# A change to a kernel

A Trainium2 kernel in Tile for eight cores. Each change is traced through the code before it is run; then its result is given, and at the end why.

## The inputs

From the reference program:

~~~python
D_MODEL = 1024
BATCH = 1
SEQ = 2048
DEPTH = 1
D_MIX = D_MODEL
D_POOL = D_MIX // 2
POOL_WINDOWS = (2, 4, 8, 16)
N_POOL_GROUPS = len(POOL_WINDOWS)
POOL_GROUP = D_POOL // N_POOL_GROUPS
D_CONV = D_MIX - D_POOL
CONV_WIDTH = 3
D_PROJ = D_POOL + 3 * D_CONV
N_EXPERTS = 16
N_EXPERT_GROUPS = 4
EXPERTS_PER_GROUP = N_EXPERTS // N_EXPERT_GROUPS
TOP_K = 2
D_EXPERT = D_MODEL // 2
EXPERT_BLOCK = 128
ALPHA = float((2 * DEPTH) ** 0.25)
BETA = float((8 * DEPTH) ** -0.25)
LN_EPS = 1e-5
kernel_name = "hybrid_pool_conv_grouped_moe_deepnorm"
_drawn_inputs = setup_float32
def setup_float32(seed: int = 0) -> dict:
    key = jax.random.key(0)
    ks = jax.random.split(key, 20)
    f32 = jnp.float32
    nrm = lambda k, shape: jax.random.normal(k, shape, f32)
    return {
        "x": nrm(ks[0], (BATCH, SEQ, D_MODEL)),
        "ln_in_g": 1.0 + 0.02 * nrm(ks[1], (D_MODEL,)),
        "ln_in_b": 0.02 * nrm(ks[2], (D_MODEL,)),
        "w_in": nrm(ks[3], (DEPTH, D_MODEL, D_PROJ)) * D_MODEL ** -0.5,
        "pool_w": nrm(ks[4], (DEPTH, N_POOL_GROUPS, POOL_GROUP, POOL_GROUP)) * POOL_GROUP ** -0.5,
        "pool_scale": 1.0 + 0.1 * nrm(ks[5], (DEPTH, D_POOL)),
        "conv_w": nrm(ks[6], (DEPTH, CONV_WIDTH, D_CONV)) * CONV_WIDTH ** -0.5,
        "conv_b": 0.02 * nrm(ks[7], (DEPTH, D_CONV)),
        "w_out": nrm(ks[8], (DEPTH, D_MIX, D_MODEL)) * (D_MIX ** -0.5 * BETA),
        "ln1_g": 1.0 + 0.02 * nrm(ks[9], (DEPTH, D_MODEL)),
        "ln1_b": 0.02 * nrm(ks[10], (DEPTH, D_MODEL)),
        "w_router": nrm(ks[11], (D_MODEL, N_EXPERTS)) * D_MODEL ** -0.5,
        "router_bias": 0.01 * nrm(ks[12], (N_EXPERTS,)),
        "exp_w1": nrm(ks[13], (DEPTH, N_EXPERTS, D_MODEL, D_EXPERT)) * D_MODEL ** -0.5,
        "exp_w3": nrm(ks[14], (DEPTH, N_EXPERTS, D_MODEL, D_EXPERT)) * D_MODEL ** -0.5,
        "exp_w2": nrm(ks[15], (DEPTH, N_EXPERTS, D_EXPERT, D_MODEL)) * (D_EXPERT ** -0.5 * BETA),
        "ln2_g": 1.0 + 0.02 * nrm(ks[16], (DEPTH, D_MODEL)),
        "ln2_b": 0.02 * nrm(ks[17], (DEPTH, D_MODEL)),
    }
def setup_float32(seed=0):
    import zlib
    import numpy as np
    out = dict(_drawn_inputs(seed))
    spreads = {}
    factors = {}
    for name, (base, spread) in spreads.items():
        noise = np.random.default_rng([zlib.crc32(name.encode()), seed]).standard_normal(out[name].shape)
        drawn = base * np.exp(spread * noise) if base else spread * noise
        out[name] = __import__('jax').numpy.asarray(drawn.astype(out[name].dtype))
    for name, factor in factors.items():
        out[name] = (out[name] * factor).astype(out[name].dtype)
    return out
def setup_inputs():
    return {k: jnp.asarray(v).astype(jnp.bfloat16) for k, v in setup_float32(0).items()}
~~~

## The kernel

This version passes the check below.

~~~python
import contextlib
import numpy as np
import concourse.bass as bass
from concourse import mybir
from concourse.replica_groups import get_cc_xor_peer_info
BF = mybir.dt.bfloat16
F32 = mybir.dt.float32
I32 = mybir.dt.int32
ALU = mybir.AluOpType
ACT = mybir.ActivationFunctionType
AX = mybir.AxisListType
G8 = [list(range(8))]
P = 128
D = 1024
T = 256
H = 16
TH = T + H
C = 48
NB = C // 16
SW = 8 * C + 2
NE = 16
ALPHA = float(2 ** 0.25)
EPS = 1e-5
WINS = (2, 4, 8, 16)
RSQRT_MAGIC = 1597463007.0
def input_shard_spec():
    return {}
def core_table():
    tab = np.zeros((8, P, 65), np.float32)
    for c in range(8):
        tab[c, :, 64] = 0.0 if c == 0 else 1.0
        for g, w in enumerate(WINS):
            for i in range(16):
                n = min(i + 1, w) if c == 0 else w
                tab[c, :, g * 16 + i] = 1.0 / n
    return tab
def const_tables():
    ident = np.eye(P, dtype=np.float32)
    su = np.triu(np.ones((P, P), np.float32), 1)
    ones = np.ones((P, P), np.float32)
    iota1 = np.tile(np.arange(1, C + 1, dtype=np.float32), (P, 1))
    tri = np.zeros((4, 4), np.float32)
    for e in range(4):
        for o in range(4):
            tri[e, o] = 1.0 if o < e else 0.0
    tri = np.tile(tri.reshape(1, 16), (P, 1))
    gk = np.tile(np.array([4, 3, 2, 1], np.float32), (P, 1))
    bits = np.array([ALPHA], np.float32).view(np.uint32)
    hi = float((bits & np.uint32(0xFFFF0000)).view(np.float32)[0])
    return np.concatenate([ident, su, ones, iota1, tri, gk, ident * hi, ident * (ALPHA - hi)], axis=1).astype(np.float32)
def kernel(tc, ins, outs):
    nc = tc.nc
    V = nc.vector
    out = outs[0]
    NCON = 5 * P + C + 20
    ctab = nc.inline_tensor(core_table(), name="core_tab")
    ktab = nc.inline_tensor(const_tables(), name="const_tab")
    with contextlib.ExitStack() as st:
        pw = st.enter_context(tc.sbuf_pool(name="wts", bufs=1))
        pc = st.enter_context(tc.sbuf_pool(name="consts", bufs=1))
        pa = st.enter_context(tc.sbuf_pool(name="acts", bufs=1))
        sb3 = st.enter_context(tc.sbuf_pool(name="stage", bufs=3))
        wk = st.enter_context(tc.sbuf_pool(name="work", bufs=2))
        pp = st.enter_context(tc.psum_pool(name="ps", bufs=2))
        x = ins["x"]
        xb = pa.tile([P, 6, D], BF, name="xb", tag="xb")
        xt = xb[:, 0:2]
        xn = xb[:, 2:4]
        xh = xb[:H, 4]
        xnh = xb[:H, 5]
        vec0 = pc.tile([16, P], BF, name="vec0")
        nc.sync.dma_start(out=vec0[0:8, :], in_=ins["ln_in_g"][:].rearrange("(k p) -> k p", p=P))
        nc.sync.dma_start(out=vec0[8:16, :], in_=ins["ln_in_b"][:].rearrange("(k p) -> k p", p=P))
        pid = nc.sync.partition_id()
        con = pc.tile([P, NCON], BF, name="con")
        nc.gpsimd.dma_start(out=con[:], in_=ktab[:, :])
        vecs = pc.tile([36, P], BF, name="vecs")
        row = 0
        for nm, n in (("ln1_g", 8), ("ln1_b", 8), ("pool_scale", 4), ("conv_w", 12), ("conv_b", 4)):
            a = ins[nm]
            if nm == "conv_w":
                src = a[0].rearrange("w (k p) -> (w k) p", p=P)
            else:
                src = a[0].rearrange("(k p) -> k p", p=P)
            nc.gpsimd.dma_start(out=vecs[row:row + n, :], in_=src)
            row += n
        ident = con[:, 0:P]
        su = con[:, P:2 * P]
        ones = con[:, 2 * P:3 * P]
        iota1 = con[:, 3 * P:3 * P + C]
        tri = con[:, 3 * P + C:3 * P + C + 16]
        gk = con[:, 3 * P + C + 16:3 * P + C + 20]
        alpha_hi = con[:, 3 * P + C + 20:4 * P + C + 20]
        alpha_lo = con[:, 4 * P + C + 20:5 * P + C + 20]
        idf = pc.tile([P, P], F32, name="idf")
        nc.sync.dma_start(out=xh, in_=x[0, bass.ds(((pid + 7) % 8) * T + (T - H), H), :])
        nc.sync.dma_start(out=xt[:, 0, :], in_=x[0, bass.ds(pid * T, P), :])
        nc.sync.dma_start(out=xt[:, 1, :], in_=x[0, bass.ds(pid * T + P, P), :])
        tab = pc.tile([P, 65], F32, name="tab")
        nc.sync.dma_start(out=tab[:], in_=ctab[bass.ds(pid, 1), :, :].rearrange("o p f -> p (o f)"))
        win = pw.tile([P, 8, 2048], BF, name="win", tag="big")
        wsrc = ins["w_in"][0].rearrange("(k p) f -> p k f", p=P)
        poolw = pc.tile([P, 4, P], BF, name="poolw")
        for lo in (0, 1536, 1024, 512):
            nc.sync.dma_start(out=win[:, :, lo:lo + 512], in_=wsrc[:, :, lo:lo + 512])
            if lo == 0:
                nc.sync.dma_start(out=poolw[:], in_=ins["pool_w"][0].rearrange("g c d -> c g d"))
        bc = {}
        def load_bc(nm):
            t_ = pc.tile([P, D], BF, name="bc_" + nm, tag="bc", bufs=3)
            a = ins[nm]
            a = a[:] if nm.startswith("ln_in") else a[0]
            nc.sync.dma_start(out=t_[:], in_=a.partition_broadcast(P))
            bc[nm] = t_
        load_bc("ln_in_g")
        load_bc("ln_in_b")
        wout = pw.tile([P, 8, D], BF, name="wout", tag="wout")
        for lo in (0, 512):
            nc.sync.dma_start(out=wout[:, :, lo:lo + 512], in_=ins["w_out"][0].rearrange("(k p) f -> p k f", p=P)[:, :, lo:lo + 512])
        wr = pc.tile([P, 8, NE], BF, name="wr")
        nc.sync.dma_start(out=wr[:], in_=ins["w_router"].rearrange("(k p) e -> p k e", p=P))
        rb = pc.tile([P, NE], BF, name="rb")
        nc.sync.dma_start(out=rb[:], in_=ins["router_bias"][:].partition_broadcast(P))
        w1 = [pw.tile([P, 8, 512], BF, name=f"w1_{j}") for j in range(2)]
        w3 = [pw.tile([P, 8, 512], BF, name=f"w3_{j}") for j in range(2)]
        w2 = [pw.tile([P, 4, D], BF, name=f"w2_{j}") for j in range(2)]
        load_bc("ln1_g")
        for j in range(2):
            if j == 1:
                load_bc("ln1_b")
            e = pid * 2 + j
            nc.sync.dma_start(out=w1[j][:], in_=ins["exp_w1"][0, bass.ds(e, 1)].rearrange("o (k p) f -> p (o k) f", p=P))
            nc.sync.dma_start(out=w3[j][:], in_=ins["exp_w3"][0, bass.ds(e, 1)].rearrange("o (k p) f -> p (o k) f", p=P))
            nc.sync.dma_start(out=w2[j][:], in_=ins["exp_w2"][0, bass.ds(e, 1)].rearrange("o (k p) f -> p (o k) f", p=P))
        load_bc("ln2_g")
        load_bc("ln2_b")
        one1 = pc.tile([1, P], F32, name="one1")
        V.memset(one1[:], 1.0)
        warm = pc.tile([1, 2], F32, name="warm")
        nc.scalar.activation(warm[:, 0:1], one1[:, 0:1], ACT.Exp)
        V.tensor_copy(idf[:], ident)
        R = [pp.tile([P, 512], F32, name=f"R{i}", tag=f"R{i}", bufs=1) for i in range(4)]
        Q = [pp.tile([P, 512], F32, name=f"Q{i}", tag=f"Q{i}", bufs=1) for i in range(2)]
        cnt = {"R": 0, "Q": 0}
        def nextR(ring=4, base=0):
            key = "R%d%d" % (ring, base)
            cnt[key] = cnt.get(key, 0) + 1
            return R[base + (cnt[key] - 1) % ring]
        def nextQ():
            cnt["Q"] += 1
            return Q[(cnt["Q"] - 1) % 2]
        def rsqrt(rs, var):
            v = wk.tile([P, 1], F32, name="rv")
            y = wk.tile([P, 1], F32, name="ry")
            a = wk.tile([P, 1], F32, name="ra")
            V.tensor_scalar(v[:], var, EPS, 256.0, ALU.add, ALU.mult)
            V.tensor_scalar(y[:].bitcast(I32), v[:].bitcast(I32), -0.5, RSQRT_MAGIC, ALU.mult, ALU.add)
            V.scalar_tensor_tensor(a[:], y[:], v[:], y[:], ALU.mult, ALU.mult)
            V.scalar_tensor_tensor(y[:], a[:], -3.0, y[:], ALU.add, ALU.mult)
            V.scalar_tensor_tensor(a[:], y[:], v[:], y[:], ALU.mult, ALU.mult)
            V.scalar_tensor_tensor(rs, a[:], -12.0, y[:], ALU.add, ALU.mult)
        v0T = pc.tile([P, 16], F32, name="v0T")
        vT = pc.tile([P, 36], F32, name="vT")
        hT = pa.tile([P, 8, TH], BF, name="hT")
        hres = [sb3.tile([P, D], F32, name=f"hres{t}", tag="st") for t in range(2)]
        mvi = pc.tile([P, 3, 2], F32, name="mvi")
        rsi = pc.tile([P, 3], F32, name="rsi")
        nmi = pc.tile([P, 3], F32, name="nmi")
        V.memset(mvi[:], 1.0)
        tv0 = pp.tile([P, 16], BF, name="tv0", tag="sm", bufs=2)
        nc.tensor.transpose(tv0[:], vec0[:, :], con[:16, 0:16])
        V.tensor_copy(v0T[:], tv0[:])
        def warm_pe(bank, n):
            for i in range(n):
                nc.tensor.matmul(bank[:, 0:384], ident, con[:, 0:384], start=True, stop=True)
        warm_pe(R[3], 18)
        def stats_in(i):
            if i == 1:
                nc.scalar.activation(xnh, xh, ACT.Identity, scale=-1.0 / (32 * D), accum_out=mvi[:H, 1, 0:1])
                nc.scalar.activation(xnh, xh, ACT.Square, scale=1.0 / 32, bias=mvi[:H, 1, 0:1], accum_out=mvi[:H, 1, 1:2])
            else:
                src = xt[:, i // 2, :]
                s6 = wk.tile([P, 2, 6], F32, name="s6")
                for q in range(2):
                    V.bn_stats(s6[:, q, :], src[:, q * 512:(q + 1) * 512])
                V.bn_aggr(mvi[:, i, :], s6[:])
            rsqrt(rsi[:, i:i + 1], mvi[:, i, 1:2])
            V.scalar_tensor_tensor(nmi[:, i:i + 1], mvi[:, i, 0:1], 32.0 if i == 1 else -1.0, rsi[:, i:i + 1], ALU.mult, ALU.mult)
        def norm_in(i):
            src, dst, p, lo = ((xt[:, 0, :], xn[:, 0, :], P, H), (xh, xnh, H, 0), (xt[:, 1, :], xn[:, 1, :], P, H + P))[i]
            if i != 1:
                V.tensor_scalar(dst[:, 0:512], src[:, 0:512], mvi[:p, i, 0:1], rsi[:p, i:i + 1], ALU.subtract, ALU.mult)
            lo_ = 0 if i == 1 else 512
            nc.scalar.activation(dst[:, lo_:D], src[:, lo_:D], ACT.Identity, scale=rsi[:p, i:i + 1], bias=nmi[:p, i:i + 1])
            tp = pp.tile([P, 8, P], BF, name="tp", tag="sm", bufs=2)
            for k in range(8):
                nc.tensor.transpose(tp[:, k, 0:p], dst[:, k * P:(k + 1) * P], con[:p, 0:p])
            if i == 1:
                th_ = wk.tile([P, 8, H], F32, name="th_", bufs=1)
                V.tensor_tensor(th_[:], tp[:, :, 0:H], v0T[:, 0:8].unsqueeze(2).to_broadcast([P, 8, H]), ALU.mult)
                V.tensor_tensor(th_[:], th_[:], v0T[:, 8:16].unsqueeze(2).to_broadcast([P, 8, H]), ALU.add)
                V.tensor_scalar(hT[:, :, 0:H], th_[:], tab[:, 64:65], None, ALU.mult)
                return
            for k in range(8):
                o_ = hT[:, k, lo:lo + p]
                if k % 2 == 0:
                    V.tensor_scalar(o_, tp[:, k, 0:p], v0T[:, k:k + 1], v0T[:, 8 + k:9 + k], ALU.mult, ALU.add)
                else:
                    nc.scalar.activation(o_, tp[:, k, 0:p], ACT.Identity, scale=v0T[:, k:k + 1], bias=v0T[:, 8 + k:9 + k])
        def residual_in(t):
            i = 2 * t
            nc.gpsimd.tensor_scalar(hres[t][:], xt[:, t, :], mvi[:, i, 0:1], rsi[:, i:i + 1], ALU.subtract, ALU.mult)
            nc.gpsimd.tensor_tensor(hres[t][:], hres[t][:], bc["ln_in_g"][:], ALU.mult)
            nc.gpsimd.tensor_tensor(hres[t][:], hres[t][:], bc["ln_in_b"][:], ALU.add)
        stats_in(1)
        stats_in(0)
        norm_in(0)
        norm_in(1)
        stats_in(2)
        norm_in(2)
        tv = pp.tile([P, 36], BF, name="tv", tag="sm", bufs=2)
        nc.tensor.transpose(tv[:], vecs[:, :], con[:36, 0:36])
        V.tensor_copy(vT[:], tv[:])
        vS = [pa.tile([P, TH], F32, name=f"vS{g}") for g in range(4)]
        zS = [pa.tile([P, TH], F32, name=f"zS{g}") for g in range(4)]
        catT = [pa.tile([P, 8, P], BF, name=f"catT{t}") for t in range(2)]
        def span(t):
            return (0, H + P) if t == 0 else (H + P, TH)
        def proj(ct, lo, hi):
            ps = nextR(2, 0 if lo < P else 2)
            for k in range(8):
                nc.tensor.matmul(ps[:, 0:hi - lo], win[:, k, ct * P:(ct + 1) * P], hT[:, k, lo:hi], start=(k == 0), stop=(k == 7))
            return ps
        pls = {}
        def pool_group(t, g):
            lo, hi = span(t)
            ps = proj(g, lo, hi)
            nc.scalar.copy(vS[g][:, lo:hi], ps[:, 0:hi - lo])
            b0 = t * P
            v = vS[g][:, b0:b0 + H + P]
            cur = v
            W = H + P
            for l in range(g + 1):
                sh = 1 << l
                lo_ = 2 * sh - 1
                nx = wk.tile([P, W], F32, name=f"s{l % 2}")
                V.tensor_tensor(nx[:, lo_:W], cur[:, lo_:W], cur[:, lo_ - sh:W - sh], ALU.add)
                cur = nx
            pl = wk.tile([P, P], BF, name="pl", bufs=7)
            V.scalar_tensor_tensor(pl[:], cur[:, H:W], 1.0 / WINS[g], v[:, H:W], ALU.mult, ALU.subtract)
            if t == 0:
                tm = wk.tile([P, H], F32, name="tm")
                V.tensor_tensor(tm[:], cur[:, H:2 * H], tab[:, g * 16:(g + 1) * 16], ALU.mult)
                V.tensor_tensor(pl[:, 0:H], tm[:], v[:, H:2 * H], ALU.subtract)
            pls[t, g] = pl
        def pool_mix(t, g):
            mx = nextR(2, 2 * t)
            nc.tensor.matmul(mx[:, 0:P], poolw[:, g, :], pls[t, g][:], start=True, stop=True)
            nc.scalar.activation(catT[t][:, g, :], mx[:, 0:P], ACT.Identity, scale=vT[:, 16 + g:17 + g])
        def conv_u(t, j):
            lo, hi = span(t)
            pu = proj(12 + j, lo, hi)
            nc.scalar.copy(zS[j][:, lo:hi], pu[:, 0:hi - lo])
        def conv_z(t, j):
            lo, hi = span(t)
            pz = proj(8 + j, lo, hi)
            V.tensor_tensor(zS[j][:, lo:hi], zS[j][:, lo:hi], pz[:, 0:hi - lo], ALU.mult)
        def conv_out(t, j):
            c0 = H + t * P
            z = zS[j]
            y = wk.tile([P, P], F32, name="y")
            nc.scalar.activation(y[:], z[:, c0:c0 + P], ACT.Identity, scale=vT[:, 28 + j:29 + j], bias=vT[:, 32 + j:33 + j])
            V.scalar_tensor_tensor(y[:], z[:, c0 - 1:c0 + P - 1], vT[:, 24 + j:25 + j], y[:], ALU.mult, ALU.add)
            V.scalar_tensor_tensor(y[:], z[:, c0 - 2:c0 + P - 2], vT[:, 20 + j:21 + j], y[:], ALU.mult, ALU.add)
            pb = proj(4 + j, c0, c0 + P)
            V.tensor_tensor(catT[t][:, 4 + j, :], y[:], pb[:, 0:P], ALU.mult)
        def each(f, t):
            for j in range(4):
                f(t, j)
        g32 = pc.tile([P, 8, NE], F32, name="g32")
        nc.gpsimd.tensor_tensor(g32[:], wr[:], vT[:, 0:8].unsqueeze(2).to_broadcast([P, 8, NE]), ALU.mult)
        b1b = pc.tile([P, 8], BF, name="b1b")
        nc.gpsimd.tensor_copy(b1b[:], vT[:, 8:16])
        bwr = pc.tile([1, NE], F32, name="bwr")
        def router_bias():
            pbw = pp.tile([P, NE], F32, name="pbw", tag="sm", bufs=2)
            for k in range(8):
                nc.tensor.matmul(pbw[0:1, :], b1b[:, k:k + 1], wr[:, k, :], start=(k == 0), stop=(k == 7))
            V.tensor_copy(bwr[:], pbw[0:1, :])
        x1 = [pa.tile([P, D], BF, name=f"x1_{t}") for t in range(2)]
        h1 = x1
        gate = [pa.tile([P, NE], F32, name=f"gate{t}") for t in range(2)]
        PA = [[pa.tile([P, 8, C], BF, name=f"PA{t}{j}") for j in range(2)] for t in range(2)]
        CT = [[pa.tile([P, NB, P], BF, name=f"CT{t}{j}") for j in range(2)] for t in range(2)]
        RX = [[None, None], [None, None]]
        rr = [None, None]
        def ln_tail(halves):
            s6 = wk.tile([P, 2, 6], F32, name="s6")
            for hf in range(2):
                V.bn_stats(s6[:, hf, :], halves[hf])
            mv = wk.tile([P, 2], F32, name="mv")
            V.bn_aggr(mv[:], s6[:])
            rs = wk.tile([P, 1], F32, name="rs")
            rsqrt(rs[:], mv[:, 1:2])
            nm = wk.tile([P, 1], F32, name="nm")
            V.scalar_tensor_tensor(nm[:], mv[:, 0:1], -1.0, rs[:], ALU.mult, ALU.mult)
            return mv, rs, nm
        def out_proj(t):
            pms = []
            for hf in range(2):
                pm = nextQ()
                for k in range(8):
                    nc.tensor.matmul(pm[:], catT[t][:, k, :], wout[:, k, hf * 512:(hf + 1) * 512], start=(k == 0), stop=(k == 7))
                pms.append(pm)
            return pms
        def ln_1(t, pms):
            r = rr[t] = hres[t]
            for hf in range(2):
                sl = slice(hf * 512, (hf + 1) * 512)
                V.scalar_tensor_tensor(r[:, sl], hres[t][:, sl], ALPHA, pms[hf][:], ALU.mult, ALU.add)
            mv, rs, nm = ln_tail([r[:, 0:512], r[:, 512:D]])
            V.tensor_scalar(r[:, 0:512], r[:, 0:512], mv[:, 0:1], rs[:, :], ALU.subtract, ALU.mult)
            nc.scalar.activation(r[:, 512:D], r[:, 512:D], ACT.Identity, scale=rs[:, :], bias=nm[:, :])
            nc.gpsimd.tensor_tensor(h1[t][:], r[:], bc["ln1_g"][:], ALU.mult)
            nc.gpsimd.tensor_tensor(h1[t][:], h1[t][:], bc["ln1_b"][:], ALU.add)
        RS = [None, None]
        SX = {}
        def route_logits(t):
            x1T = wk.tile([P, 8, P], F32, name="x1T", tag="xo", bufs=1)
            for q in range(2):
                tx = pp.tile([P, 4, P], F32, name="tx", tag="sm", bufs=2)
                for k in range(4):
                    nc.tensor.transpose(tx[:, k, :], rr[t][:, (4 * q + k) * P:(4 * q + k + 1) * P], idf[:])
                if q == 0:
                    V.tensor_copy(x1T[:, 0:4], tx[:])
                else:
                    nc.scalar.copy(x1T[:, 4:8], tx[:])
            plg = pp.tile([P, NE], F32, name="plg", tag="sm", bufs=2)
            for k in range(8):
                nc.tensor.matmul(plg[:], x1T[:, k, :], g32[:, k, :], start=(k == 0), stop=False)
            nc.tensor.matmul(plg[:], one1[:, :], bwr[:, :], start=False, stop=True)
            rt = lambda shape, nm, dt=F32: wk.tile(shape, dt, name=nm, bufs=1)
            mx = rt([P, 1], "mx")
            V.tensor_reduce(mx[:], plg[:], AX.X, ALU.max, negate=True)
            ex = rt([P, NE], "ex")
            sm = rt([P, 1], "smx")
            nc.scalar.activation(ex[:], plg[:], ACT.Exp, bias=mx[:], accum_out=sm[:])
            V.reciprocal(sm[:], sm[:])
            pr = rt([P, NE], "pr")
            V.tensor_scalar(pr[:], ex[:], sm[:], None, ALU.mult)
            sel = rt([P, NE], "sel")
            V.tensor_tensor(sel[:], pr[:], rb[:], ALU.add)
            s4 = sel[:].rearrange("p (g e) -> p g e", e=4)
            pairs = rt([P, 4, 6], "pairs")
            V.tensor_tensor(pairs[:, :, 0:3], s4[:, :, 0:3], s4[:, :, 1:4], ALU.add)
            V.tensor_tensor(pairs[:, :, 3:5], s4[:, :, 0:2], s4[:, :, 2:4], ALU.add)
            V.tensor_tensor(pairs[:, :, 5:6], s4[:, :, 0:1], s4[:, :, 3:4], ALU.add)
            gs = rt([P, 4], "gs")
            V.tensor_reduce(gs[:], pairs[:], AX.X, ALU.max)
            oth = s4.unsqueeze(2).to_broadcast([P, 4, 4, 4])
            own = s4.unsqueeze(3).to_broadcast([P, 4, 4, 4])
            cmp = rt([P, 4, 4, 4], "cmp")
            V.tensor_tensor(cmp[:], oth, own, ALU.is_gt)
            ceq = rt([P, 4, 4, 4], "ceq")
            V.tensor_tensor(ceq[:], oth, own, ALU.is_equal)
            gm = rt([P, 1], "gm")
            V.tensor_reduce(gm[:], gs[:], AX.X, ALU.max)
            ceqf = ceq[:].rearrange("p g e o -> p g (e o)")
            V.tensor_tensor(ceqf, ceqf, tri.unsqueeze(1).to_broadcast([P, 4, 16]), ALU.mult)
            V.scalar_tensor_tensor(gs[:], gs[:], gm[:], gk, ALU.is_equal, ALU.mult)
            V.tensor_tensor(cmp[:], cmp[:], ceq[:], ALU.add)
            gm2 = rt([P, 1], "gm2")
            V.tensor_reduce(gm2[:], gs[:], AX.X, ALU.max)
            nb = rt([P, 4, 4], "nb")
            V.tensor_reduce(nb[:], cmp[:], AX.X, ALU.add)
            V.tensor_scalar(gs[:], gs[:], gm2[:], None, ALU.is_equal)
            mg = rt([P, 4, 4], "mg")
            V.tensor_scalar(mg[:], nb[:], 2.0, None, ALU.is_lt)
            M = rt([P, NE], "M", BF)
            V.tensor_tensor(M[:].rearrange("p (g e) -> p g e", e=4), mg[:], gs[:].unsqueeze(2).to_broadcast([P, 4, 4]), ALU.mult)
            RS[t] = pr, M
        def route_rank(t):
            pr, M = RS[t]
            rt = lambda shape, nm, dt=F32: wk.tile(shape, dt, name=nm, bufs=1)
            prk = pp.tile([P, 2, NE], F32, name="prk", tag="sm", bufs=2)
            nc.tensor.matmul(prk[:, 0, :], su, M[:], start=True, stop=True)
            nc.tensor.matmul(prk[:, 1, :], ones, M[:], start=True, stop=True)
            rk = rt([P, NE], "rk", BF)
            V.scalar_tensor_tensor(rk[:], prk[:, 0, :], 1.0, M[:], ALU.add, ALU.mult)
            rkv = rk[:].rearrange("p (r j) -> p r j", j=2)
            cnv = prk[:, 1, :].rearrange("p (r j) -> p r j", j=2)
            for j in range(2):
                V.tensor_tensor(PA[t][j][:], iota1.unsqueeze(1).to_broadcast([P, 8, C]), rkv[:, :, j].unsqueeze(2).to_broadcast([P, 8, C]), ALU.is_equal)
                SX[t, j] = sb3.tile([P, 8, SW], BF, name=f"SX{t}{j}", tag="st")
                nc.scalar.copy(SX[t, j][:, :, 8 * C:SW], cnv)
            pmk = rt([P, NE], "pmk")
            V.tensor_tensor(pmk[:], pr[:], M[:], ALU.mult)
            den = rt([P, 1], "den")
            V.tensor_reduce(den[:], pmk[:], AX.X, ALU.add)
            V.reciprocal(den[:], den[:])
            V.tensor_scalar(gate[t][:], pmk[:], den[:], 0.5, ALU.mult, ALU.mult)
        def dispatch(t, j, ks):
            for k in ks:
                pd = (nextQ() if (t, j) == (1, 1) else nextR())[:, 0:8 * C]
                nc.tensor.matmul(pd, x1[t][:, k * P:(k + 1) * P], PA[t][j][:].rearrange("p r c -> p (r c)"), start=True, stop=True)
                o_ = SX[t, j][:, :, k * C:(k + 1) * C]
                pv = pd.rearrange("p (r c) -> p r c", c=C)
                if k % 8 in (1, 3, 6):
                    V.tensor_copy(o_, pv)
                else:
                    nc.scalar.copy(o_, pv)
        def dispatch_send(t, j):
            if t == 1 and j == 1:
                RX[t][j] = gath[:, 1].rearrange("p r d -> p (r d)")[:, 0:8 * SW].rearrange("p (r f) -> p r f", r=8)
            else:
                RX[t][j] = pa.tile([P, 8, SW], BF, name=f"RX{t}{j}", tag="rx", bufs=3)[:]
            with tc.collective(replica_groups=G8, shared_outs=[RX[t][j]], sems=1) as cc:
                (recv,) = cc.sems
                cc.remote_dma_broadcast_einops(RX[t][j], SX[t, j][:], remote_sem=recv, rearrange="R p S f -> S p R f")
                cc.wait_inc(recv, 16, acquire=[RX[t][j]])
        def combine_weights(t):
            gv = gate[t][:].rearrange("p (r j) -> p r j", j=2)
            for j in range(2):
                PG = wk.tile([P, NB, 8, 16], BF, name="PG")
                V.tensor_tensor(PG[:].rearrange("p b r a -> p r b a"), PA[t][j][:].rearrange("p r (b a) -> p r b a", a=16), gv[:, :, j].unsqueeze(2).unsqueeze(3).to_broadcast([P, 8, NB, 16]), ALU.mult)
                pt = pp.tile([P, NB, P], BF, name="pt", tag="sm", bufs=2)
                for b in range(NB):
                    nc.tensor.transpose(pt[:, b], PG[:, b].rearrange("p r a -> p (r a)"), ident)
                V.tensor_copy(CT[t][j][:], pt[:])
        each(pool_group, 0)
        each(conv_u, 0)
        each(conv_z, 0)
        residual_in(0)
        each(pool_mix, 0)
        each(conv_out, 0)
        pms0 = out_proj(0)
        ln_1(0, pms0)
        each(pool_group, 1)
        each(conv_u, 1)
        each(conv_z, 1)
        residual_in(1)
        router_bias()
        each(pool_mix, 1)
        each(conv_out, 1)
        gath = pw.tile([P, 2, 8, D], BF, name="gath", tag="big")
        RY = [None, None]
        nt = pa.tile([1, 4], I32, name="nt")
        nf = pa.tile([1, 4], F32, name="nf")
        zero = {}
        for t in range(2):
            RY[t] = (pw.tile([P, 2, NB, D], BF, name="RY0", tag="wout") if t == 0 else
                     pa.tile([P, 2, NB, D], BF, name="RY1", tag="xb"))
        def nodep(inst, on):
            tc.add_manual_dep(inst.ins, on.ins.name, mybir.DependencyInfo(mybir.DependencyClass.NoSync, mybir.DependencyReason.DATA), reason="shape register")
        SR = {}
        def expert_sizes(t):
            V.tensor_reduce(nf[:, 2 * t:2 * t + 2], RX[t][0][0:1, :, 8 * C:SW].rearrange("p r c -> p c r"), AX.X, ALU.max)
            V.tensor_scalar(nt[:, 2 * t:2 * t + 2], nf[:, 2 * t:2 * t + 2], 2.0, float(C), ALU.max, ALU.min)
            _, ns = nc.values_load_multi_w_load_instructions(nt[0:1, 2 * t:2 * t + 2], engines=[mybir.EngineType.PE], min_val=2, max_val=C, skip_runtime_bounds_check_because="clamped to 2..C by the instruction above")
            for j in range(2):
                n = ns[j]
                u = 2 * t + j
                sr = [nc.tensor.shape_register(3 * u + i) for i in range(3)]
                SR[u] = sr, nc.tensor.move_shape(sr, [[(1, n), (SW, 8)], [(1, n), (C, 8)], [(1, (n + 31) // 64 * 510 + 2), (1, 1)]])
        hids = {}
        def expert_up(t, j, hts):
            u = 2 * t + j
            X = RX[t][j]
            sr, ms = SR[u]
            if u not in hids:
                hids[u] = wk.tile([P, 4, NB, 8, 16], BF, name="hid")
            hid = hids[u]
            for ht in hts:
                hs = slice(ht * P, (ht + 1) * P)
                p1, p3 = (nextR()[:, 0:8 * C].rearrange("p (r c) -> p r c", c=C) for _ in range(2))
                for pt, w in ((p1, w1), (p3, w3)):
                    for k in range(8):
                        mm = nc.tensor.matmul(pt.shape_from_register(sr[1]), w[j][:, k, hs], X[:, :, k * C:(k + 1) * C].shape_from_register(sr[0]), start=(k == 0), stop=(k == 7))
                        nodep(mm, ms)
                th = wk.tile([P, 8, C], F32, name="th")
                nc.scalar.activation(th[:], p1, ACT.Tanh, scale=0.5)
                V.scalar_tensor_tensor(th[:], th[:], 1.0, p1, ALU.add, ALU.mult)
                V.tensor_tensor(hid[:, ht].rearrange("p b r a -> p r b a"), th[:].rearrange("p r (b a) -> p r b a", a=16), p3.rearrange("p r (b a) -> p r b a", a=16), ALU.mult)
        SY = {}
        def expert_down(t, j, groups):
            u = 2 * t + j
            hid = hids[u]
            sr, ms = SR[u]
            if u not in SY:
                SY[u] = sb3.tile([P, NB, D], BF, name=f"SY{t}{j}", tag="st")
            for g in groups:
                b, hf = g // 2, g % 2
                sl = slice(hf * 512, (hf + 1) * 512)
                py = nextQ()
                for k in range(4):
                    lhsT = hid[:, k, b].rearrange("p r a -> p (r a)")
                    if b == 2:
                        mm = nc.tensor.matmul(py[:].shape_from_register(sr[2]), lhsT, w2[j][:, k, sl].shape_from_register(sr[2]), start=(k == 0), stop=(k == 3))
                        nodep(mm, ms)
                    else:
                        nc.tensor.matmul(py[:], lhsT, w2[j][:, k, sl], start=(k == 0), stop=(k == 3))
                (nc.scalar.copy if hf == 0 else V.tensor_copy)(SY[u][:, b, sl], py[:])
        def expert_send(t, j):
            u = 2 * t + j
            dst = RY[t][:, j]
            with tc.collective(replica_groups=G8, shared_outs=[dst], sems=1) as cc:
                (recv,) = cc.sems
                cc.remote_dma_broadcast_einops(dst, SY[u][:], remote_sem=recv, rearrange="R (S a) b c -> S (R a) b c")
                cc.wait_inc(recv, 16, acquire=[dst])
        pfs = {}
        def combine(t, js):
            for hf in range(2):
                if (t, hf) not in pfs:
                    pfs[t, hf] = nextR()
                pf = pfs[t, hf]
                if 0 in js:
                    for q, al in enumerate((alpha_hi, alpha_lo)):
                        nc.tensor.matmul(pf[:], al, h1[t][:, hf * 512:(hf + 1) * 512], start=(q == 0), stop=False)
                for j in js:
                    for b in range(NB):
                        nc.tensor.matmul(pf[:], CT[t][j][:, b, :], RY[t][:, j, b, hf * 512:(hf + 1) * 512], start=False, stop=(j == 1 and b == NB - 1))
        def send_to_rank0(cc, recv, dst, src, rows):
            for arm in tc.SwitchCoreId([mybir.EngineType.Pool, mybir.EngineType.SP], n=128):
                r = arm.logical % 8
                if r == 0:
                    n = sum(bin(get_cc_xor_peer_info(arm.logical ^ q, q, node_id_4=arm.node_id_4).peer_dma_mask).count("1") for q in range(1, 8))
                    cc.wait_entry_barrier(synchronizes=[dst])
                    cc.wait_inc(recv, n, acquire=[dst])
                    nc.sync.dma_start(out=rows[:, 0], in_=src)
                    nc.sync.dma_start(out=rows[:, 1:8], in_=dst[:, 1:8])
                else:
                    to = get_cc_xor_peer_info(arm.logical, r, node_id_4=arm.node_id_4)
                    cc.remote_dma(dst[:, r], src, remote_sem=recv, pid=to.peer_pid, routing_id=to.peer_routing_id, dma_engine_mask=to.peer_dma_mask)
        def finish_half(t):
            mv, rs, nm = ln_tail([pfs[t, 0][:], pfs[t, 1][:]])
            xo = wk.tile([P, D], BF, name="xo", tag="xo", bufs=1)
            orow = out[0].rearrange("(r t p) f -> t p r f", p=P, t=2)[t]
            with tc.collective(replica_groups=G8, shared_outs=[gath[:, t]], sems=2, stream=f"rank0_{t}") as cc:
                for hf in range(2):
                    sl = slice(hf * 512, (hf + 1) * 512)
                    if hf == 0:
                        V.tensor_scalar(xo[:, sl], pfs[t, 0][:], mv[:, 0:1], rs[:, :], ALU.subtract, ALU.mult)
                    else:
                        nc.scalar.activation(xo[:, sl], pfs[t, 1][:], ACT.Identity, scale=rs[:, :], bias=nm[:, :])
                    V.tensor_tensor(xo[:, sl], xo[:, sl], bc["ln2_g"][:, sl], ALU.mult)
                    V.tensor_tensor(xo[:, sl], xo[:, sl], bc["ln2_b"][:, sl], ALU.add)
                    g_ = gath[:, t, :, sl]
                    send_to_rank0(cc, cc.sems[hf], g_, xo[:, sl], orow[:, :, sl])
        with tc.manual_schedule(engines={mybir.EngineType.PE}):
            route_logits(0)
            pms1 = out_proj(1)
            route_rank(0)
            dispatch(0, 0, range(8))
            dispatch_send(0, 0)
            dispatch(0, 1, range(8))
            dispatch_send(0, 1)
            expert_sizes(0)
            ln_1(1, pms1)
            route_logits(1)
            expert_up(0, 0, range(4))
            route_rank(1)
            for q in range(4):
                dispatch(1, 0, (2 * q, 2 * q + 1))
                expert_down(0, 0, (q,))
            dispatch_send(1, 0)
            expert_down(0, 0, (4, 5))
            expert_send(0, 0)
            for q in range(4):
                expert_up(0, 1, (q,))
                dispatch(1, 1, (2 * q, 2 * q + 1))
            dispatch_send(1, 1)
            combine_weights(0)
            expert_sizes(1)
            expert_down(0, 1, range(6))
            expert_send(0, 1)
            expert_up(1, 0, range(4))
            combine(0, range(2))
            finish_half(0)
            expert_down(1, 0, range(6))
            expert_send(1, 0)
            combine_weights(1)
            expert_up(1, 1, range(4))
            expert_down(1, 1, range(6))
            expert_send(1, 1)
            combine(1, (0,))
            combine(1, (1,))
            finish_half(1)
~~~

## The check

Each version is built for the chip and then run in the instruction-level simulator with its race detector on. The run must end, and the outputs must be finite and agree with the reference within bounds. A version can fail by a data race, a semaphore race, a deadlock, NaN or inf, wrong values, a read of memory that it has not written, or a refusal by the build. The simulator fills memory that was never written with NaN and refuses most reads of bytes that still belong to an earlier tile. Tile gives a tile its slot at its first write; tiles of one tag take their slots in the order in which the code first writes them, while other ready work may be reordered; a deadlock over slots is found when the kernel is built. The race detector takes semaphore waits and drains, with what follows from them, as order. Queue order serves between TensorE's matmuls and transposes, except in the row-tile case below; on another engine it does not order a compute instruction's write after an earlier compute instruction's read, whatever the distance. It also counts as data races, when nothing orders them, two engines on one PSUM bank and 32-partition quadrant, reads included; two matmuls from different row tiles of one tiling mode into one bank and quadrant; and two Pool instructions in which different Q7 cores both read or both write the same 16 partitions, the cores being counted from each operand's start partition. A wait on an engine's compute instruction covers its earlier compute instructions. Most reads of SBUF or PSUM bytes last written under another tensor's name are refused, padding included.

## Change 1, to the kernel above

~~~diff
--- before.py
+++ after.py
@@ -71,6 +71,10 @@
         vec0 = pc.tile([16, P], BF, name="vec0")
         nc.sync.dma_start(out=vec0[0:8, :], in_=ins["ln_in_g"][:].rearrange("(k p) -> k p", p=P))
         nc.sync.dma_start(out=vec0[8:16, :], in_=ins["ln_in_b"][:].rearrange("(k p) -> k p", p=P))
+        hres = [sb3.tile([P, D], F32, name=f"hres{t}", tag="st") for t in range(2)]
+        lrow = hres[1][0:1, :].bitcast(BF).rearrange("o (q d) -> o q d", q=2)
+        nc.sync.dma_start(out=lrow[:, 0, :], in_=ins["ln_in_g"][:].rearrange("(o d) -> o d", o=1))
+        nc.sync.dma_start(out=lrow[:, 1, :], in_=ins["ln_in_b"][:].rearrange("(o d) -> o d", o=1))
         pid = nc.sync.partition_id()
         con = pc.tile([P, NCON], BF, name="con")
         nc.gpsimd.dma_start(out=con[:], in_=ktab[:, :])
@@ -105,15 +109,13 @@
             nc.sync.dma_start(out=win[:, :, lo:lo + 512], in_=wsrc[:, :, lo:lo + 512])
             if lo == 0:
                 nc.sync.dma_start(out=poolw[:], in_=ins["pool_w"][0].rearrange("g c d -> c g d"))
-        bc = {}
+        bc = {nm: pc.tile([P, D], BF, name="bc_" + nm, tag="bc", bufs=3) for nm in ("ln_in_g", "ln_in_b")}
         def load_bc(nm):
             t_ = pc.tile([P, D], BF, name="bc_" + nm, tag="bc", bufs=3)
             a = ins[nm]
             a = a[:] if nm.startswith("ln_in") else a[0]
             nc.sync.dma_start(out=t_[:], in_=a.partition_broadcast(P))
             bc[nm] = t_
-        load_bc("ln_in_g")
-        load_bc("ln_in_b")
         wout = pw.tile([P, 8, D], BF, name="wout", tag="wout")
         for lo in (0, 512):
             nc.sync.dma_start(out=wout[:, :, lo:lo + 512], in_=ins["w_out"][0].rearrange("(k p) f -> p k f", p=P)[:, :, lo:lo + 512])
@@ -124,16 +126,17 @@
         w1 = [pw.tile([P, 8, 512], BF, name=f"w1_{j}") for j in range(2)]
         w3 = [pw.tile([P, 8, 512], BF, name=f"w3_{j}") for j in range(2)]
         w2 = [pw.tile([P, 4, D], BF, name=f"w2_{j}") for j in range(2)]
-        load_bc("ln1_g")
-        for j in range(2):
-            if j == 1:
-                load_bc("ln1_b")
-            e = pid * 2 + j
-            nc.sync.dma_start(out=w1[j][:], in_=ins["exp_w1"][0, bass.ds(e, 1)].rearrange("o (k p) f -> p (o k) f", p=P))
-            nc.sync.dma_start(out=w3[j][:], in_=ins["exp_w3"][0, bass.ds(e, 1)].rearrange("o (k p) f -> p (o k) f", p=P))
-            nc.sync.dma_start(out=w2[j][:], in_=ins["exp_w2"][0, bass.ds(e, 1)].rearrange("o (k p) f -> p (o k) f", p=P))
-        load_bc("ln2_g")
-        load_bc("ln2_b")
+        def late_loads():
+            load_bc("ln1_g")
+            for j in range(2):
+                if j == 1:
+                    load_bc("ln1_b")
+                e = pid * 2 + j
+                nc.sync.dma_start(out=w1[j][:], in_=ins["exp_w1"][0, bass.ds(e, 1)].rearrange("o (k p) f -> p (o k) f", p=P))
+                nc.sync.dma_start(out=w3[j][:], in_=ins["exp_w3"][0, bass.ds(e, 1)].rearrange("o (k p) f -> p (o k) f", p=P))
+                nc.sync.dma_start(out=w2[j][:], in_=ins["exp_w2"][0, bass.ds(e, 1)].rearrange("o (k p) f -> p (o k) f", p=P))
+            load_bc("ln2_g")
+            load_bc("ln2_b")
         one1 = pc.tile([1, P], F32, name="one1")
         V.memset(one1[:], 1.0)
         warm = pc.tile([1, 2], F32, name="warm")
@@ -162,7 +165,6 @@
         v0T = pc.tile([P, 16], F32, name="v0T")
         vT = pc.tile([P, 36], F32, name="vT")
         hT = pa.tile([P, 8, TH], BF, name="hT")
-        hres = [sb3.tile([P, D], F32, name=f"hres{t}", tag="st") for t in range(2)]
         mvi = pc.tile([P, 3, 2], F32, name="mvi")
         rsi = pc.tile([P, 3], F32, name="rsi")
         nmi = pc.tile([P, 3], F32, name="nmi")
@@ -173,7 +175,15 @@
         def warm_pe(bank, n):
             for i in range(n):
                 nc.tensor.matmul(bank[:, 0:384], ident, con[:, 0:384], start=True, stop=True)
-        warm_pe(R[3], 18)
+        warm_pe(R[3], 8)
+        for q, nm in enumerate(("ln_in_g", "ln_in_b")):
+            for hf in range(2):
+                sl = slice(hf * 512, (hf + 1) * 512)
+                pb_ = nextQ()
+                nc.tensor.matmul(pb_[:], con[0:1, 2 * P:3 * P], lrow[:, q, sl], start=True, stop=True)
+                nc.scalar.copy(bc[nm][:, sl], pb_[:])
+        late_loads()
+        warm_pe(R[3], 6)
         def stats_in(i):
             if i == 1:
                 nc.scalar.activation(xnh, xh, ACT.Identity, scale=-1.0 / (32 * D), accum_out=mvi[:H, 1, 0:1])
@@ -270,8 +280,14 @@
             z = zS[j]
             y = wk.tile([P, P], F32, name="y")
             nc.scalar.activation(y[:], z[:, c0:c0 + P], ACT.Identity, scale=vT[:, 28 + j:29 + j], bias=vT[:, 32 + j:33 + j])
-            V.scalar_tensor_tensor(y[:], z[:, c0 - 1:c0 + P - 1], vT[:, 24 + j:25 + j], y[:], ALU.mult, ALU.add)
-            V.scalar_tensor_tensor(y[:], z[:, c0 - 2:c0 + P - 2], vT[:, 20 + j:21 + j], y[:], ALU.mult, ALU.add)
+            for sh, w in ((1, 24), (2, 20)):
+                zs = z[:, c0 - sh:c0 + P - sh]
+                if t == 0:
+                    V.scalar_tensor_tensor(y[:], zs, vT[:, w + j:w + j + 1], y[:], ALU.mult, ALU.add)
+                else:
+                    yt = wk.tile([P, P], F32, name="yt")
+                    nc.gpsimd.tensor_scalar(yt[:], zs, vT[:, w + j:w + j + 1], None, ALU.mult)
+                    nc.gpsimd.tensor_tensor(y[:], y[:], yt[:], ALU.add)
             pb = proj(4 + j, c0, c0 + P)
             V.tensor_tensor(catT[t][:, 4 + j, :], y[:], pb[:, 0:P], ALU.mult)
         def each(f, t):
@@ -405,7 +421,7 @@
                 nc.tensor.matmul(pd, x1[t][:, k * P:(k + 1) * P], PA[t][j][:].rearrange("p r c -> p (r c)"), start=True, stop=True)
                 o_ = SX[t, j][:, :, k * C:(k + 1) * C]
                 pv = pd.rearrange("p (r c) -> p r c", c=C)
-                if k % 8 in (1, 3, 6):
+                if k % 8 in ((1, 3, 6) if t == 0 else (2, 5)):
                     V.tensor_copy(o_, pv)
                 else:
                     nc.scalar.copy(o_, pv)
@@ -433,15 +449,16 @@
         residual_in(0)
         each(pool_mix, 0)
         each(conv_out, 0)
-        pms0 = out_proj(0)
-        ln_1(0, pms0)
         each(pool_group, 1)
         each(conv_u, 1)
-        each(conv_z, 1)
         residual_in(1)
         router_bias()
-        each(pool_mix, 1)
-        each(conv_out, 1)
+        with tc.manual_schedule(engines={mybir.EngineType.PE}):
+            pms0 = out_proj(0)
+            ln_1(0, pms0)
+            each(conv_z, 1)
+            each(pool_mix, 1)
+            each(conv_out, 1)
         gath = pw.tile([P, 2, 8, D], BF, name="gath", tag="big")
         RY = [None, None]
         nt = pa.tile([1, 4], I32, name="nt")
@@ -546,16 +563,17 @@
                     V.tensor_tensor(xo[:, sl], xo[:, sl], bc["ln2_b"][:, sl], ALU.add)
                     g_ = gath[:, t, :, sl]
                     send_to_rank0(cc, cc.sems[hf], g_, xo[:, sl], orow[:, :, sl])
-        with tc.manual_schedule(engines={mybir.EngineType.PE}):
+        with tc.manual_schedule(engines={mybir.EngineType.PE, mybir.EngineType.DVE}):
             route_logits(0)
             pms1 = out_proj(1)
             route_rank(0)
             dispatch(0, 0, range(8))
             dispatch_send(0, 0)
+            ln_1(1, pms1)
             dispatch(0, 1, range(8))
             dispatch_send(0, 1)
+        with tc.manual_schedule(engines={mybir.EngineType.PE}):
             expert_sizes(0)
-            ln_1(1, pms1)
             route_logits(1)
             expert_up(0, 0, range(4))
             route_rank(1)
~~~

### Trace

1. The hunks, in order.
 - `hres` moves up. `lrow`, a BF view of `hres[1][0:1, :]`, receives two DMAs (tag `st`, 3 slots).
 - `bc` for `ln_in_g` and `ln_in_b` becomes two unwritten tiles of tag `bc`; their broadcast DMAs go.
 - The ln1, expert and ln2 loads move into `late_loads`.
 - `warm_pe` goes from 18 to 8 + 6. Between them, four K=1 matmuls into Q and four ScalarE copies fill `bc`.
 - `conv_out` for t=1 uses Pool with a new tile `yt`.
 - The copy split in `dispatch` for t=1 changes.
 - `out_proj(0)`, `ln_1(0)`, `conv_z(1)`, `pool_mix(1)` and `conv_out(1)` enter a PE-ordered block, after `residual_in(1)`.
 - The last block is split. Its first part also orders DVE, and `ln_1(1)` comes before `dispatch(0, 1)`.

2. `lrow`: `[1, 1024]` F32 is 4096 bytes, viewed as 2048 BF elements and split into q=2, d=1024. The first DMA fills bytes 0..2047 of partition 0 and the second fills 2048..4095. The matmuls read `lrow[:, q, sl]`, with `sl` 0:512 and then 512:1024, so every byte read has been written, and under the name hres1. `residual_in(1)` later writes all of `hres[1]`, partition 0 included. That write follows PE reads of the same tile, and Tile tracks such a write after a read. Its first instruction reads only `xt`, `mvi` and `rsi`, so partitions 1..127 are not read before they are written.

3. Is the broadcast legal and correct? `con[0:1, 2*P:3*P]` is row 0 of `ones`, K=1 and M=128. The moving operand is `[1, 512]` BF and the output is 512 F32, exactly one bank. Each output element is 1.0 times one bf16 value, which is exact, and the ScalarE copy back to BF is exact. Banks run Q0, Q1, Q0, Q1: the third matmul must wait for the first copy, and Tile tracks same-bank accesses. Each has `start=True`, which by the Trainium skill's PSUM page clears the bits for the bank and quadrants written and overwrites. After four calls the Q count is even, so `out_proj(0)` still takes Q0 and Q1. All 1024 columns of both `bc` tiles are written before `residual_in` reads them.

4. Tag `bc`: first writes come in the order ln_in_g, ln_in_b, ln1_g. `ln1_b` needs a release, which comes from the last read of `ln_in_g` in `residual_in(1)`. Does that read depend on `ln1_b` or on a load behind it? `residual_in(1)` needs `xt`, the statistics and both ln_in vectors; none follows `ln1_b`. `ln_1(0)` needs `ln1_b`, and `residual_in(1)` is now issued before it. `ln2_g` takes the slot of `ln_in_b`; `ln2_b` waits for the `ln1_g` multiply in `ln_1(1)`. No cycle forms.

5. Tag `st` has a changed first-write order: hres1 (the DMA), hres0 (`residual_in(0)`), SX00, SX01, SX10, SX11, SY00. SX01 is the fourth tile on three slots. Must it take the oldest, that of hres1? hres1 is last read by the transposes of `route_logits(1)`, which come after `dispatch(0, 1)` in the code; the copies of that dispatch write SX01, so in a fixed rotation they would wait for those later transposes. Slots, however, come from a free pool, not from a rotation. The accesses to hres0 end with the transposes of `route_logits(0)` and the Pool multiply of `ln_1(0)`, both ahead of `route_rank(0)` in the code. Its slot is thus the free one, and SX01 takes it. SX10 and SX11 then take those of hres1 and SX00, free after `route_logits(1)` and `dispatch_send(0, 0)`. SY00 takes SX01's after its send. A cycle is not shown by the printed rule, though the place remains the riskiest.

6. Space: `yt` adds 512 bytes times 2 buffers.
 - `wts`: 32768 + 16384 + 49152 = 98304.
 - `consts`, padded to 32 bytes: 11680.
 - `acts`: 12288 + 3·4352 + 4096 + 4096 + 128 + 3072 + 3072 + 18528 + 64 = 58400.
 - `stage`: 3·6176 = 18528.
 - `work`: 22368 before, 23392 after.
 The total is 210304, against about 208 KiB. It fits by about 2,500 bytes.

7. Pool in `conv_out(1, j)`: `zs`, `vT`, `yt` and `y` are all in SBUF and start at partition 0, so each Q7 core keeps its own 16 partitions. With c0 = 144, sh=1 reads columns 143..270 and sh=2 reads 142..269. Columns 142 and 143 come from span (0, 144) at t=0 and the rest from span (144, 272); `conv_z(1)` precedes. `y` passes from ScalarE to Pool twice and then to DVE, and each handoff is a tracked dependency. Product then sum differs from the fused form at most by F32 rounding.

8. The reordered first block: `conv_u(1)` writes `zS` columns 144..271 before `conv_z(1)` reads them. For t=1 the ring uses R2 and R3, each use waiting for the evacuation of the earlier one. `pl` has 7 buffers: `pool_group(1, 3)` is the eighth and needs the one read by `pool_mix(0, 0)`, earlier in the code. `out_proj(0)` on PE needs only catT0 and `wout`. This holds.

9. The DVE-ordered block: its order is the code order. `ln_1(1)` needs `pms1`, which PE computes before `route_rank(0)`, and `hres[1]` from Pool. The copies of `dispatch(0, 1)` wait behind `ln_1(1)` on DVE, but nothing in `ln_1(1)` waits for that dispatch. PE may stall on the four R banks, but only until DVE goes on. Q1 and Q0 of `pms1` are consumed there, long before `expert_down`. `expert_sizes(0)` only loses its fixed DVE position; its wait for RX stays in `dispatch_send`.

10. `dispatch` at t=1: k 2 and 5 go to DVE, and 0, 1, 3, 4, 6, 7 to ScalarE. All eight column ranges of SX are still written, and both engines may read PSUM.

11. No fault was found. The riskiest access is the early first write of `hres[1]`, which makes it the oldest tile of `st`; allocation from the free pool, with hres0 finished before `route_rank(0)`, closes it. The remaining doubt is slot order and the width-changing bitcast. The forecast is a pass.

Verdict before the run: it passes the check (chance of passing: 75 in 100).

### Result

The version passed the check.

## Why change 1 passed

A near version deadlocked:

~~~text
concourse.bass_interp.DeadlockException: Deadlock detected!
Tile bc_ln2_b_168 (needed by I-169, InstDMACopy from kernel.py::116) is waiting for a slot of tag 'bc' of pool 'consts' (bufs=3); all of that tag's slots are held by bc_ln1_b_161, bc_ln1_g_156, bc_ln2_g_166.
If the tiles on a line above must be live at the same time, raise bufs= for their tag or give some of them another tag.
Core 0, ins I-202, InstTensorCopy from kernel.py::183 deadlocked waiting for instruction I-169, InstDMACopy from kernel.py::116 to start in instruction I-202
[cut]
~~~

From that version to this one (the hunks that bear on the fault; 4 others are left out):

~~~diff
--- before.py
+++ after.py
@@ -126,14 +127,15 @@
         w3 = [pw.tile([P, 8, 512], BF, name=f"w3_{j}") for j in range(2)]
         w2 = [pw.tile([P, 4, D], BF, name=f"w2_{j}") for j in range(2)]
-        load_bc("ln1_g")
-        for j in range(2):
-            if j == 1:
-                load_bc("ln1_b")
-            e = pid * 2 + j
-            nc.sync.dma_start(out=w1[j][:], in_=ins["exp_w1"][0, bass.ds(e, 1)].rearrange("o (k p) f -> p (o k) f", p=P))
-            nc.sync.dma_start(out=w3[j][:], in_=ins["exp_w3"][0, bass.ds(e, 1)].rearrange("o (k p) f -> p (o k) f", p=P))
-            nc.sync.dma_start(out=w2[j][:], in_=ins["exp_w2"][0, bass.ds(e, 1)].rearrange("o (k p) f -> p (o k) f", p=P))
-        load_bc("ln2_g")
-        load_bc("ln2_b")
+        def late_loads():
+            load_bc("ln1_g")
+            for j in range(2):
+                if j == 1:
+                    load_bc("ln1_b")
+                e = pid * 2 + j
+                nc.sync.dma_start(out=w1[j][:], in_=ins["exp_w1"][0, bass.ds(e, 1)].rearrange("o (k p) f -> p (o k) f", p=P))
+                nc.sync.dma_start(out=w3[j][:], in_=ins["exp_w3"][0, bass.ds(e, 1)].rearrange("o (k p) f -> p (o k) f", p=P))
+                nc.sync.dma_start(out=w2[j][:], in_=ins["exp_w2"][0, bass.ds(e, 1)].rearrange("o (k p) f -> p (o k) f", p=P))
+            load_bc("ln2_g")
+            load_bc("ln2_b")
         one1 = pc.tile([1, P], F32, name="one1")
         V.memset(one1[:], 1.0)
@@ -180,6 +181,7 @@
                 sl = slice(hf * 512, (hf + 1) * 512)
                 pb_ = nextQ()
-                nc.tensor.matmul(pb_[:], con[32:33, 2 * P:3 * P], lrow[:, q, sl], start=True, stop=True)
+                nc.tensor.matmul(pb_[:], con[0:1, 2 * P:3 * P], lrow[:, q, sl], start=True, stop=True)
                 nc.scalar.copy(bc[nm][:, sl], pb_[:])
+        late_loads()
         warm_pe(R[3], 6)
         def stats_in(i):
~~~

The place most open to breakage is tag `bc`, which has three slots. The two ln_in tiles used to be first written by a DMA. They are now first written by `nc.scalar.copy(bc[nm][:, sl], pb_[:])`, and Tile gives a slot at the first write, in code order.

In the near version the `load_bc` calls for ln1 and ln2 stood above those copies. Its message shows the result: `bc_ln1_b`, `bc_ln1_g` and `bc_ln2_g` hold all three slots, and `bc_ln2_b` waits for one. The instruction reported as blocked behind that DMA is an `InstTensorCopy` from line 183, which by the hunk header is `nc.scalar.copy(bc[nm][:, sl], pb_[:])`, the ScalarE copy that first writes an ln_in tile. The ln1 tiles are released only after `ln_1`, whose input `hres` comes through `residual_in`, and that reads the ln_in tiles. This is a cycle.

Here `late_loads()` is called after the loop of copies, so the order is ln_in_g, ln_in_b, ln1_g, ln1_b, ln2_g, ln2_b. The later three reuse the slots freed by `residual_in(1)` and `ln_1(1)`. `residual_in(1)` reads none of the three, and `ln_1(1)` reads only `ln1_b`, whose slot comes from `residual_in(1)`, so no cycle forms.

The other printed difference is the row of `con` in the broadcast matmul, `con[32:33, 2 * P:3 * P]` before and `con[0:1, 2 * P:3 * P]` now; four hunks are not printed. The message names only tag `bc`.

On a chip. No chip run of this version is shown, and a pass in the simulator leaves that open.

The trace in hindsight. The forecast was right. Step 4 decided it: it listed the first writes of `bc` in code order and traced the releases without finding a cycle. It did not say that the place of `late_loads()` secures that order, and step 11 ranked tag `st` as the riskiest place instead.

One step is partly false. Step 9 says that `expert_sizes(0)` "only loses its fixed DVE position"; in the kernel before the change that block ordered PE alone, so there was no such position to lose. Step 4 is true where it says that `residual_in(1)` is now issued before `ln_1(0)`, but the kernel before the change had the other order and passed too, so the pass does not show that this order is needed. The sums of step 6 are right: 98304 + 11680 + 58400 + 18528 + 23392 give 210304.

The pass settles the doubts about `st` slots, the bitcast and space.

To carry over. When a pool tile's first write moves from a load to a later compute instruction, list the first writes of its tag again in code order, and check that no later tile of that tag takes a slot before it.
